# A change to a kernel

A Trainium2 kernel in Tile. Each change is traced through the code before it is run; then its result is given, and at the end why.

## The inputs

From the reference program:

~~~python
D_MODEL = 1024
BATCH = 1
SEQ = 256
DEPTH = 2
N_A = DEPTH // 2
N_B = DEPTH - N_A
N_META = 16
POOL_WINDOWS = (2, 4, 8, 16)
N_POOL_GROUPS = len(POOL_WINDOWS)
POOL_GROUP_DIM = D_MODEL // N_POOL_GROUPS
MAX_WINDOW = max(POOL_WINDOWS)
N_HEADS = 8
QK_NOPE_DIM = 128
QK_ROPE_DIM = 64
V_HEAD_DIM = 128
Q_LORA_RANK = 384
KV_LORA_RANK = 256
ROPE_THETA = 10000.0
ATTN_SCALE = (QK_NOPE_DIM + QK_ROPE_DIM) ** -0.5
Q_BLOCK = 128
N_EXPERT_GROUPS = 4
EXPERTS_PER_GROUP = 8
N_EXPERTS = N_EXPERT_GROUPS * EXPERTS_PER_GROUP
TOP_K_IN_GROUP = 2
D_EXPERT = 256
MOE_GROUP_ROWS = 256
RMS_EPS = 1e-6
NEG_INF = -1e30
D_FF = 2816
NORM_EPS = 1e-6
NSA_HEADS = 8
NSA_KV_HEADS = 2
NSA_GROUP = NSA_HEADS // NSA_KV_HEADS
NSA_HEAD_DIM = 64
CMP_BLOCK = 32
CMP_STRIDE = 16
SEL_BLOCK = 64
SEL_TOPK = 16
WINDOW = 512
FORCE_SCORE = 1e4
SSD_HEADS = 16
SSD_HEAD_DIM = 64
SSD_D_INNER = SSD_HEADS * SSD_HEAD_DIM
SSD_GROUPS = 2
SSD_STATE = 128
SSD_CONV = 4
SSD_CHUNK = 128
SSD_NORM_EPS = 1e-5
def setup_inputs(seed=0):
    out = dict(first_inputs(seed))
    for name, value in second_inputs(seed + 1).items():
        if name != "x":
            out[name + "_2"] = value
    return out
def setup_inputs(seed=0):
    import zlib
    import numpy as np
    out = dict(_drawn_inputs(seed))
    spreads = {}
    factors = {'b_q_norm': 3.362,
     'router_g_bias': 3.202,
     'a_cmp_pe_k_2': 191.128,
     'a_cmp_pe_v_2': 8.0,
     'c_w1_2': 8.0,
     'c_w2_2': 8.0,
     'c_ln_b_2': 5.739,
     'c_k_k_2': 7.438}
    for name, (base, spread) in spreads.items():
        noise = np.random.default_rng([zlib.crc32(name.encode()), seed]).standard_normal(out[name].shape)
        drawn = base * np.exp(spread * noise) if base else spread * noise
        out[name] = __import__('jax').numpy.asarray(drawn.astype(out[name].dtype))
    for name, factor in factors.items():
        out[name] = (out[name] * factor).astype(out[name].dtype)
    return out
~~~

## The kernel

This version passes the check below. Parts that the changes do not touch are left out, as marked.

~~~python
import math
from contextlib import ExitStack, contextmanager
import numpy as np
import concourse.bass as bass
import concourse.tile as tile
from concourse import mybir
F32 = mybir.dt.float32
R32 = mybir.dt.float32r
BF16 = mybir.dt.bfloat16
I32 = mybir.dt.int32
AF = mybir.ActivationFunctionType
OP = mybir.AluOpType
AX = mybir.AxisListType
PSUM = bass.MemoryType.PSUM
P = 128
D = 1024
S = 256
NM = 16
L = S + NM
KD = D // P
NE = 32
CAP = 32
NG = NE // 4
NF = 22
NEG = -1e30
def blocks(w):
# ... lines 27 to 32 stand in the diff
        out.append(np.ascontiguousarray(b[i:i + 16].transpose(1, 0, 2)).reshape(-1))
    return np.concatenate(out)
def pad_cols(w, n):
    return np.concatenate([w, np.zeros((w.shape[0], n - w.shape[1]), w.dtype)], 1)
def cols(v):
    v = np.asarray(v).reshape(-1)
    return v.reshape(-1, P).T
VECS1 = [("a_norm", 8), ("a_scale", 8), ("kv_norm", 8), ("kv_lat", 2), ("b_norm", 8), ("q_norm", 3),
         ("ffn0", 8), ("ffn1", 8)]
TAB = [("ident", 128), ("pcol", 8)]
# ... lines 43 to 49 stand in the diff
XT = 8
WINDOWS = (2, 4, 8, 16)
def offsets(spec):
    out, o = {}, 0
    for n, k in spec:
# ... lines 55 to 57 left out
def tables():
    i = np.arange(P)
    inv = 10000.0 ** (-np.arange(0, 64, 2, dtype=np.float32) / np.float32(64))
    ang = np.arange(L, dtype=np.float32)[:, None] * inv.astype(np.float32)[None, :]
# ... lines 62 to 66 left out
    t = {
        "ident": np.eye(P),
        "mask": np.where(np.arange(L)[None, :] - 144 <= i[:, None], 0.0, NEG),
# ... lines 70 to 74 left out
    t["cmask"] = ok.reshape(P, 32)
    t["cadd"] = np.where(ok, 0.0, NEG).reshape(P, 32)
    t["upto"] = i[:, None] <= i[None, :]
    t["after"] = i[:, None] > i[None, :]
    same = (i[:, None] // 64) == (i[None, :] // 64)
# ... lines 80 to 85 left out
    return {name: np.concatenate([t[n].astype(np.float32) for n, _ in tab], 1)
            for name, tab in (("tab", TAB), ("taba", TABA), ("tabm", TABM), ("tabr", TABR))}
def bands():
    s, t = np.arange(L)[:, None], np.arange(L)[None, :]
    out = []
    for o, n, m in ((0, P, 144), (P, P, 144), (2 * P, 16, 16)):
# ... lines 92 to 94 left out
        out.append(pad_rows(b.reshape(n, -1), P))
    out.append((np.arange(P)[:, None] < np.arange(P)[None, :]).astype(np.float32))
    return np.ascontiguousarray(np.concatenate(out, 1))
def fm(a):
    n, d = a.shape
    return np.ascontiguousarray(a.T.reshape(d // P, P, n).transpose(1, 0, 2))
def pack1(a):
# ... lines 102 to 105 left out
    v = [a["a_norm"][0], a["a_scale"][0], a["kv_norm"], a["kv_lat_norm"], a["b_norm"][0], a["b_q_norm"][0],
# ... lines 107 to 110 left out
    o["a_w"] = np.ascontiguousarray(a["a_w"][0].reshape(4, 2, P, 256).transpose(2, 0, 1, 3)).reshape(-1)
    r = np.concatenate([a["router_g"], a["router_e"]], 2)
    o["wr"] = np.ascontiguousarray(r.reshape(2, KD, P, 36).transpose(2, 0, 1, 3))
    o["br"] = np.concatenate([a["router_g_bias"], a["router_e_bias"]], 1)
    gu = np.concatenate([a["w_gate"], a["w_up"]], 3).reshape(2, NG, 4, 2, 4, P, 512)
# ... lines 116 to 125 stand in the diff
        o[f"w_o{g}"] = blocks(a["b_w_o"][0][512 * g:512 * g + 512])
    return o
VECS2 = [("final", 8)] + [(f"n{l}{i}", 8) for l in range(2) for i in range(6)] + [
    ("conv", 48), ("convb", 12), ("dskip", 8), ("ssdn", 8), ("mu", 48), ("w0", 8), ("a0", 8), ("kk", 8), ("ka", 8),
    ("rk", 8), ("lnb", 8)]
def ffn_gu(g, u):
    K, M = g.shape
    b = np.stack([w.reshape(K // P, P, M // P, P).transpose(2, 0, 1, 3) for w in (g, u)], 1)
    return tiles(b.reshape(-1, P, P))
def rows_major(w):
    K, M = w.shape
    return np.ascontiguousarray(w.reshape(-1, 2048 // M, P, M).transpose(0, 2, 1, 3)).reshape(-1)
def pad_rows(w, n):
    return np.concatenate([w, np.zeros((n - w.shape[0], w.shape[1]), w.dtype)], 0)
def pack2(a):
    o = {}
    for l in range(2):
        for f in (1, 2):
            o[f"gu{l}{f}"] = ffn_gu(a[f"ffn{f}_w_gate_2"][l], a[f"ffn{f}_w_up_2"][l])
            o[f"dn{l}{f}"] = blocks(a[f"ffn{f}_w_down_2"][l])
# ... lines 146 to 151 left out
    gd = pad_cols(np.concatenate([pad_cols(w[:, 1280:z0], 32), w[:, d0:]], 1), P)
# ... lines 153 to 155 left out
    o["w_in"] = blocks(np.concatenate([gd] + xz + [kv[0], kv[2], kv[4], kv[1], kv[3], kv[5], w[:, hq]], 1))
    wo = a["ab_w_out_2"][0]
    o["w_outs"] = blocks(wo[512:])
    o["w_outa"] = blocks(wo[hq])
    o["pw1"] = np.ascontiguousarray(np.stack([a[f"a_cmp_w1_{n}_2"][0].reshape(16, P, 64).transpose(1, 0, 2)
                                              for n in "kv"], 1)).reshape(-1)
    o["pw2"] = np.ascontiguousarray(np.stack([a[f"a_cmp_w2_{n}_2"][0] for n in "kv"], 1))
    o["ppe"] = np.ascontiguousarray(np.stack([a[f"a_cmp_pe_{n}_2"][0].reshape(16, P).T for n in "kv"], 1))
# ... lines 164 to 173 left out
    o["cw_k"] = blocks(a["c_w_k_2"][0])
    o["cw_r"] = rows_major(a["c_w_r_2"][0])
    o["cw_v"] = np.ascontiguousarray(a["c_w_v_2"][0].reshape(KD, P, 4, S).transpose(2, 1, 0, 3)).reshape(-1)
    wo = a["c_w_o_2"][0]
    o["cw_o0"], o["cw_o1"] = blocks(wo[:512]), blocks(wo[512:])
    o["cwa1"] = rows_major(np.concatenate([pad_cols(a[f"c_{n}1_2"][0], 128) for n in "wa"], 1))
    o["cg1"] = rows_major(pad_cols(a["c_g1_2"][0], 256))
    o["cwa2"] = np.concatenate([pad_rows(a[f"c_{n}2_2"][0], 128) for n in "wa"], 1).reshape(-1)
    o["cg2"] = blocks(pad_rows(a["c_g2_2"][0], 256))
# ... lines 183 to 185 left out
def setup(tc, st, I):
    c = Ctx()
    c.tc, c.nc, c.I = tc, tc.nc, I
    nc = c.nc
    c.cst = st.enter_context(tc.tile_pool(name="cst", bufs=1))
    c.ps = st.enter_context(tc.tile_pool(name="ps", bufs=1, space=PSUM))
# ... lines 192 to 195 left out
    c.eps6 = c.cst.tile([P, 1], F32, name="eps6")
    nc.vector.memset(c.eps6, 1e-6)
    c.t = {}
    c.places, c.place = [], 0
    c.halves, c.half = [], 0
# ... lines 201 to 209 left out
def wtile(c):
    c.place += 1
    p, tag = c.places[c.place % len(c.places)]
    return p.tile([P, 2048], F32, tag=tag, name="w")
def table(c, pool, name, spec):
    c.t.update(vecs(c, name, spec, pool))
def vecs(c, name, spec, pool):
    off, n = offsets(spec)
    t = pool.tile([P, n], F32, name=name)
    c.nc.sync.dma_start(t, c.I[name])
    return {k: t[:, o:o + w] for k, (o, w) in off.items()}
def bank(c):
    c.n += 1
    c.turn += 1
    i = c.rot[c.turn % len(c.rot)]
    return c.ps.tile([P, 512], F32, tag=f"ps{i}", name=f"p{c.n}")
@contextmanager
def kept(c, n):
    rot, out = c.rot, []
    for i in rot[-n:]:
# ... lines 230 to 232 left out
        out.append(f)
# ... lines 234 to 236 left out
def weave(source, most):
    live, now, n = [], 0.0, 0
    while True:
        while len(live) < most:
            g = source()
            if g is None:
                break
            live.append([now, n, g])
# ... lines 245 to 250 left out
        if y is None:
# ... lines 252 to 255 left out
def wload(c, name, i, n=2048):
    t = wtile(c)
    a = c.I[name]
    c.nc.sync.dma_start(t[:, :n], bass.AP(tensor=a.tensor, offset=a.offset + i * P * 2048, ap=[[n, P], [1, n]]))
    return t
@contextmanager
def halves(c, n):
    with c.tc.tile_pool(name=f"hl{c.n}", bufs=1, side="right") as p:
        old = c.halves
        c.halves = old + [(p, len(old) + i) for i in range(n)]
        yield
        c.halves = old
def split(c, w, o, n=1024, place=None):
    if place is None:
        c.half += 1
        place = c.half
    p, i = c.halves[place % len(c.halves)]
    h = p.tile([P, 1024], R32, tag=f"wh{i}", name="wh")
    l = p.tile([P, 1024], R32, tag=f"wl{i}", name="wl")
    c.last = [c.nc.scalar.activation(h[:, :n], w[:, o:o + n], AF.Copy),
              c.nc.vector.tensor_tensor(l[:, :n], w[:, o:o + n], h[:, :n], op=OP.subtract)]
    return h, l
def mm3(c, out, wh, wl, ah, al, start, stop):
    mm = c.nc.tensor.matmul
    mm(out, wh, ah, start=start, stop=False, skip_group_check=True)
# ... lines 281 to 288 stand in the diff
    def part(self, i, place=None):
        if i not in self.p:
            if i and i - 1 not in self.p:
                self.part(i - 1)
            if i % 2 == 0:
                self.w = wload(self.c, self.name, i // 2, min(16, self.nb - 8 * i) * P)
            if self.free and place is None:
                n, more = -(-self.nb // 8), len(self.c.halves) - self.free
                if i >= n - more:
                    place = self.free + i - (n - more)
                elif i >= n - more - self.free:
                    place = i - (n - more - self.free)
            with ExitStack() as st:
                for b in self.behind:
                    st.enter_context(self.c.tc.issue_after(b.ins))
                self.p[i] = split(self.c, self.w, i % 2 * 1024, min(8, self.nb - 8 * i) * P, place)
            self.behind = self.c.last
        return self.p[i]
    def ahead(self, n):
        c, old = self.c, self.c.places
        c.places = old[:BASE]
        for i in range(n):
# ... lines 311 to 330 stand in the diff
    for m in range(M):
        p = bank(c)
        with ExitStack() as st:
            if then and m == M - 1:
                d.part((M * K - 1) // 8)
                then.ahead(AHEAD)
                for i in c.last:
                    st.enter_context(c.tc.issue_after(i.ins))
            d.col(m, p[:, :N], src)
            evac(m, p[:, :N])
        if late and m:
            late(m - 1)
        if fill:
            fill(m)
    if late:
        late(M - 1)
def toks(N):
    return [(t, t * P, min(P, N - t * P)) for t in range(-(-N // P))]
def rows_rstd(c, pool, xs, n, out):
    nc = c.nc
    s = pool.tile([P, 2], F32, name="ss", bufs=3)
    for i, x in enumerate(xs):
        junk = pool.tile([P, 1024], F32, name="junk")
        nc.scalar.activation(junk[:n, :x.shape[-1]], x, AF.Square, accum_out=s[:n, i:i + 1])
    if len(xs) > 1:
        nc.vector.tensor_tensor(s[:n, :1], s[:n, :1], s[:n, 1:], op=OP.add)
    nc.scalar.activation(out, s[:n, :1], AF.Sqrt, bias=c.eps6[:n], scale=1.0 / D)
    nc.vector.reciprocal(out, out)
def spread(c, pool, p, tk, dim, eps):
    nc = c.nc
    col = pool.tile([P, len(tk)], F32, name="col", bufs=2)
    for n in sorted({n for _, _, n in tk}):
        t = [i for i, _, w in tk if w == n]
# ... lines 364 to 370 left out
def rstd(c, pool, x, K, N, dim, eps, name="rs"):
    nc = c.nc
    tk = toks(N)
    p = bank(c)
    for k in range(K):
        sq = pool.tile([P, N], F32, name="sq" + name, bufs=2)
        nc.scalar.activation(sq, x(k), AF.Square)
        for t, o, n in tk:
            nc.tensor.matmul(p[:n, t:t + 1], sq[:, o:o + n], c.ones[:, :1], start=k == 0 and t == 0,
                             stop=k == K - 1, skip_group_check=True)
    r = pool.tile([P, N], F32, name=name)
    nc.scalar.activation(r, spread(c, pool, p, tk, dim, eps)[:, :N], AF.Copy)
    return r
class Squares:
    def __init__(self, c, pool, K, name="sum"):
        self.c, self.pool, self.K, self.name, self.k = c, pool, K, name, 0
# ... lines 387 to 409 stand in the diff
def parts(c, h, l, x, scale=None):
    nc = c.nc
    if scale is None:
        nc.scalar.activation(h, x, AF.Copy)
        nc.vector.tensor_tensor(l, x, h, op=OP.subtract)
    else:
        nc.scalar.activation(h, x, AF.Copy, scale=scale)
        nc.vector.scalar_tensor_tensor(l, x, scale, h, op0=OP.mult, op1=OP.subtract)
def pool_mixer(c, x, v):
    nc, tc = c.nc, c.tc
    tk = toks(L)
    with ExitStack() as st:
        st.enter_context(halves(c, 2))
        p = st.enter_context(tc.tile_pool(name="pm", bufs=1))
        w = wload(c, "a_w", 0)
        xt = p.tile([P, 3, D], F32, name="xt")
        for t, o, n in tk:
            nc.sync.dma_start(xt[:n, t], c.I["h0t"][o:o + n])
        band = p.tile([P, 4 * 304 + P], F32, name="band")
        nc.sync.dma_start(band, c.I["band"])
        nc.gpsimd.tensor_copy(c.bef, band[:, 4 * 304:])
        c.late()
        xh = p.tile([P, KD, L], R32, name="xh")
        xl = p.tile([P, KD, L], R32, name="xl")
        for k in range(KD):
            parts(c, xh[:, k], xl[:, k], x[:, k], v["a_norm"][:, k:k + 1])
        wp = [split(c, w, o) for o in (0, 1024)]
# ... lines 437 to 439 left out
        z = p.tile([P, 3, D], F32, name="z", bufs=2)
        for u in range(2):
            for t, o, n in tk:
                q = bank(c)
                for j in range(2):
                    g = 2 * u + j
                    for k in range(2):
                        a = slice(j * 512 + k * 256, j * 512 + k * 256 + 256)
                        mm3(c, q[:n, j * 256:j * 256 + 256], xh[:, 2 * g + k, o:o + n], xl[:, 2 * g + k, o:o + n],
# ... lines 449 to 453 left out
        for m in range(KD):
            q = bank(c)
            for t, o, n in tk:
                r = min(144, L - o)
                b = t * 576 + m // 2 * r
                nc.tensor.matmul(q[:, o:o + r], z[:n, t, m * P:m * P + P], band[:n, b:b + r], start=t == 0, stop=t == 2,
                                 skip_group_check=True)
            nc.vector.scalar_tensor_tensor(x[:, m], q[:, :L], v["a_scale"][:, m:m + 1], x[:, m], op0=OP.mult,
                                           op1=OP.add)
def first_of(c, p, out, cand, T, n):
# ... lines 464 to 468 left out
    nc.vector.tensor_reduce(m, k, axis=AX.X, op=OP.min)
    nc.vector.tensor_tensor(out, k, m[:, :, None].to_broadcast([P, T, n]), op=OP.is_equal)
def slots(c, q, tok, sl, rank, E1, E2):
    nc = c.nc
    T = len(tok)
    u = q.tile([P, T, NE], F32, name="su")
    w = q.tile([P, 2, T, NE], F32, name="sw")
    io = c.slot[:, None, :NE].to_broadcast([P, T, NE])
    nc.vector.tensor_scalar(u, rank, float(CAP), 16384.0, op0=OP.is_ge, op1=OP.mult)
    nc.vector.tensor_tensor(u, u, rank, op=OP.add)
    nc.vector.scalar_tensor_tensor(u, io, float(CAP), u, op0=OP.mult, op1=OP.add)
# ... lines 480 to 486 stand in the diff
    with ExitStack() as st:
        st.enter_context(ring(c, MORE[layer]))
        p = st.enter_context(tc.tile_pool(name="moe", bufs=1))
        br = c.br[:, layer]
        hh = p.tile([P, T, D], R32, name="hh")
        hl = p.tile([P, T, D], R32, name="hlo")
        rows = p.tile([P, 4, N], F32, name="rows")
# ... lines 494 to 498 left out
        with ExitStack() as s2:
            q = s2.enter_context(tc.tile_pool(name="route", bufs=1))
# ... lines 501 to 503 left out
            xt = q.tile([P, T, D], F32, name="xt")
# ... lines 505 to 507 left out
            for h in range(2):
# ... lines 509 to 512 left out
                for k in range(4 * h, 4 * h + 4):
                    for t, o, n in tok:
                        nc.tensor.matmul(pl[:n, t * 36:t * 36 + 36], x[:, k, o:o + n], c.wr[:, k],
                                         start=k == 0 and t == 0, stop=k == KD - 1, skip_group_check=True)
# ... lines 517 to 530 left out
            nc.vector.tensor_reduce(gm, g, axis=AX.X, op=OP.max)
# ... lines 532 to 544 left out
            for i, E in enumerate((E1, E2)):
                m = q.tile([P, T], F32, name=f"m{i}")
                nc.vector.tensor_reduce(m, em, axis=AX.X, op=OP.max)
# ... lines 548 to 551 left out
                mx.append(m)
# ... lines 553 to 576 left out
        def experts(lp):
            G = 256
            for gg in range(NG // 2):
                if gg:
                    nc.vector.tensor_scalar(sl[:, :2], sl[:, :2], -float(G), None, op0=OP.add)
                Sm = lp.tile([P, T, G], R32, name="Sm", bufs=2)
# ... lines 583 to 589 left out
                for k in range(KD):
                    xT.append(lp.tile([P, G], F32, name="xT", bufs=XT))
                    pg = bank(c)
                    for t, o, n in tok:
                        for i, hx in enumerate((hh, hl)):
                            nc.tensor.matmul(pg[:, :G], hx[:n, t, k * P:k * P + P], Sm[:n, t],
                                             start=t == 0 and i == 0, stop=t == T - 1 and i == 1)
                    gk = gain[:, k:k + 1]
# ... lines 598 to 603 left out
                for g in (2 * gg, 2 * gg + 1):
                    so = g % 2 * P
                    po = bank(c)
                    for hf in range(2):
                        ws = [moe_tile(c, layer, g, hf * 4 + j) for j in range(4)]
# ... lines 609 to 621 left out
                    ws = [moe_tile(c, layer, g, 8 + j) for j in range(4)]
                    y = [lp.tile([P, 512], F32, name="y", bufs=3) for _ in range(2)]
                    for nh in range(2):
                        py = bank(c)
                        for f in range(2):
                            for j in range(4):
                                nc.tensor.matmul(py[32 * j:32 * j + 32], hT[:, f, 32 * j:32 * j + 32],
                                                 ws[j][:, f * D + nh * 512:f * D + nh * 512 + 512], start=f == 0,
# ... lines 630 to 634 left out
                    sc = lp.tile([P, N], F32, name="sc", bufs=2)
                    s1 = lp.tile([P, N], F32, name="sc1")
                    pc = c.t["pcol"][:, g:g + 1]
                    for i, o in enumerate((s1, sc)):
                        nc.vector.scalar_tensor_tensor(o, rows[:, i], pc, rows[:, 2 + i], op0=OP.is_equal, op1=OP.mult)
                    nc.vector.tensor_tensor(sc, sc, s1, op=OP.add)
                    for k in range(KD):
                        pz = bank(c)
                        nc.tensor.matmul(pz[:, :N], y[k // 4][:, k % 4 * P:k % 4 * P + P], sc, start=True, stop=True)
                        nc.vector.tensor_tensor(x[:, k], x[:, k], pz[:, :N], op=OP.add)
# ... lines 645 to 647 left out
        for t, o, n in tok:
            nc.tensor.matmul(pcn[:, :NE], c.onb[:n], Eb[:n, t], start=t == 0, stop=t == T - 1)
        nc.vector.tensor_reduce(cnt[:, 0, :1], pcn[:, :NE], axis=AX.X, op=OP.max)
        nc.vector.tensor_scalar(cnt[:, 1, :8], c.slot[:, 1:9], float(CAP), cnt[:, 0, :1], op0=OP.mult, op1=OP.is_lt)
        nc.vector.tensor_reduce(cnt[:, 0, 1:2], cnt[:, 1, :8], axis=AX.X, op=OP.add)
# ... lines 653 to 658 stand in the diff
                beyond = lp.tile([P, T, NE], F32, name="beyond")
                nc.vector.tensor_scalar(rank, rank, -float(CAP), None, op0=OP.add)
                nc.vector.tensor_scalar(beyond, rank, 0.0, 65536.0, op0=OP.is_lt, op1=OP.mult)
                nc.vector.tensor_tensor(rank, rank, beyond, op=OP.add)
                slots(c, lp, tok, sl, rank, E1, E2)
            with tc.tile_pool(name="exq", bufs=1) as lp:
                experts(lp)
def moe_tile(c, layer, g, j):
    t = wtile(c)
    c.nc.sync.dma_start(t, c.I["moe"][layer, g, j])
    return t
def rope(c, p, out, raw, N, o, rows=P, name="rp"):
    nc = c.nc
    pr = bank(c)
    nc.tensor.matmul(pr[:rows, :N], c.t["rot"][:rows, :rows], raw[:rows], start=True, stop=True)
    t = p.tile([P, N], F32, name=name)
    nc.vector.tensor_tensor(t[:rows], pr[:rows, :N], c.t["sin"][:rows, o:o + N], op=OP.mult)
    nc.vector.tensor_tensor(out, raw[:rows], c.t["cos"][:rows, o:o + N], op=OP.mult)
    nc.vector.tensor_tensor(out, out, t[:rows], op=OP.add)
def softmax(c, p, s, ps, n, mask, scale):
    nc = c.nc
    nc.vector.scalar_tensor_tensor(s[:, :n], ps, scale, mask, op0=OP.mult, op1=OP.add)
    m = p.tile([P, 2], F32, name="smx", bufs=4)
    nc.vector.tensor_reduce(m[:, :1], s[:, :n], axis=AX.X, op=OP.max, negate=True)
# ... lines 683 to 694 stand in the diff
        kn = p.tile([P, H, L], F32, name="kn")
        kr = p.tile([P, L], F32, name="kr")
        vt = p.tile([P, 3, D], F32, name="vt")
        qr = p.tile([P, 4, S], F32, name="qr")
# ... lines 699 to 724 stand in the diff
            for k in range(2):
# ... lines 726 to 733 stand in the diff
                                               op1=OP.mult)
                parts(c, qh[:, k], ql[:, k], cq[:, k])
            dense(c, "w_uk", 2, H, L, lambda k: (lh[:, k], ll[:, k]),
                  lambda m, ps: nc.scalar.activation(kn[:, m], ps, AF.Copy))
            wf = wload(c, "w_uv", 0)
            hl = [split(c, wf, k * D) for k in range(2)]
            for t, o, n in toks(L):
                for nh in range(2):
                    pv = bank(c)
                    a = slice(nh * 512, nh * 512 + 512)
                    for k in range(2):
# ... lines 745 to 747 left out
                        else:
                            nc.tensor.matmul(pv[:n], lat[:, k, o:o + n], wf[:, k * D + nh * 512:k * D + nh * 512 + 512],
                                             start=k == 0, stop=k == 1)
                    nc.scalar.activation(vt[:n, t, nh * 512:nh * 512 + 512], pv[:n], AF.Copy)
        with tc.tile_pool(name="att", bufs=1) as q:
            oh = q.tile([P, H, S], R32, name="oh")
            ol = q.tile([P, H, S], R32, name="ol")
            qn = q.tile([P, H, S], F32, name="qn")
            have = {"q": 0, "o": 0}
            def queries():
                uq = Dense(c, "w_uq", 3, 12)
                src = lambda k: (qh[:, k], ql[:, k])
                late = None
                for m in range(12):
                    ps = bank(c)
                    uq.col(m, ps[:, :S], src)
# ... lines 764 to 766 left out
                    if m < 4:
                        t = q.tile([P, S], F32, name="qrr", bufs=2)
                        nc.scalar.activation(t, ps[:, :S], AF.Copy)
                        late = lambda m=m, t=t: rope(c, q, qr[:, m], t, S, NM, name="qrp")
# ... lines 771 to 774 left out
            def out(g):
                d = Dense(c, f"w_o{g}", 4, KD)
                for m in range(KD):
                    ps = bank(c)[:, :S]
                    d.col(m, ps, lambda k: (oh[:, 4 * g + k], ol[:, 4 * g + k]))
                    nc.vector.tensor_tensor(x[:, m, NM:], x[:, m, NM:], ps, op=OP.add)
                    yield 1.3, 0
            def head(hd):
# ... lines 783 to 786 left out
                for b in range(2):
                    n = NM + P + b * P
# ... lines 789 to 791 left out
                    nc.tensor.matmul(ps[:, :n], qr[rh, hd // 2, qs], kr[rh, :n], start=False, stop=True)
                    s = q.tile([P, L], F32, name="s", bufs=6)
                    softmax(c, q, s, ps[:, :n], n, c.t["mask"][:, L - n:], scale)
                    sc.append(s)
# ... lines 796 to 798 left out
                for b in range(2):
                    n = NM + P + b * P
# ... lines 801 to 807 left out
                    nc.vector.tensor_copy(pT[:NM, full, qs], pt[:NM, full * P:full * P + P])
# ... lines 809 to 813 left out
                nc.tensor.matmul(po[:, :P], vt[:NM, 1, vs], pT[:NM, 1, :P], start=False, stop=False)
                nc.tensor.matmul(po[:, P:S], vt[:, 1, vs], pT[:, 1, P:], start=False, stop=False)
                nc.tensor.matmul(po[:, P:S], vt[:NM, 2, vs], pT[:NM, 2, P:], start=False, stop=True)
                parts(c, oh[:, hd], ol[:, hd], po[:, :S])
# ... lines 818 to 829 left out
class Final:
    def __init__(self, c, x, gain):
        self.c, self.x, self.gain, self.stack = c, x, gain, ExitStack()
        p = self.stack.enter_context(c.tc.tile_pool(name="fin", bufs=1, side="right"))
        self.r = rstd(c, p, lambda k: x[:, k], KD, S, D, c.eps6)
    def chunk(self, k):
        pin(self.c, self.c.nc.vector.scalar_tensor_tensor(self.x[:, k], self.x[:, k], self.gain[:, k:k + 1], self.r,
# ... lines 837 to 839 left out
def router(c, layer, gain):
    c.nc.sync.dma_start(c.wr, c.I["wr"][:, layer])
    c.nc.gpsimd.tensor_tensor(c.wr, c.wr, gain[:, :, None].to_broadcast([P, KD, 36]), op=OP.mult)
def block1(c, upto=9):
    nc = c.nc
    with ExitStack() as st:
        st.enter_context(ring(c, 12 - BASE))
        p = st.enter_context(c.tc.tile_pool(name="b1", bufs=1))
        x = c.cst.tile([P, KD, L], F32, name="x")
        v = vecs(c, "vec1", VECS1, p)
        for k in range(0, KD, 2):
            nc.sync.dma_start(x[:, k:k + 2], c.I["h0"][:, k:k + 2])
# ... lines 852 to 856 left out
        c.slot = p.tile([P, 256], F32, name="slot")
        nc.gpsimd.iota(c.slot, pattern=[[1, 256]], base=0, channel_multiplier=0, allow_small_or_imprecise_dtypes=True)
        def late():
            table(c, c.cst, "tab", TAB)
            c.ident = c.t["ident"]
            router(c, 0, v["ffn0"])
            b = c.I["br"]
# ... lines 864 to 873 stand in the diff
def second(c, st):
    p = st.enter_context(c.tc.tile_pool(name="b2", bufs=1))
    v = vecs(c, "vec2", VECS2, p)
    st.enter_context(halves(c, AHEAD))
    return v
class Normed:
    def __init__(self, c, x, gain, coef):
        self.c, self.x, self.stack, self.r = c, x, ExitStack(), None
        nc = c.nc
        self.p = p = self.stack.enter_context(c.tc.tile_pool(name=f"nrm{c.n}", bufs=1, side="right"))
        self.g = p.tile([P, KD], F32, name="pg")
        nc.vector.tensor_scalar(self.g, gain, coef, None, op0=OP.mult)
        self.h = p.tile([P, KD, S], F32, name="h")
        self.sq = Squares(c, p, KD)
    def add(self, m, ps):
        nc = self.c.nc
        self.sq.add(ps)
        nc.vector.tensor_scalar(self.h[:, m], ps, self.g[:, m:m + 1], None, op0=OP.mult)
        if m == KD - 2:
            s = self.p.tile([P, 1], F32, name="pre")
            pin(self.c, nc.scalar.activation(s, self.c.eps6, AF.Sqrt))
    def chunk(self, k):
        nc, p, x = self.c.nc, self.p, self.x
        if self.r is None:
            self.r = self.sq.done(p)
# ... lines 899 to 903 left out
class Normal:
    def __init__(self, c, p, x, gain, prev, d):
        self.c, self.p, self.x = c, p, x
        self.h = p.tile([P, KD, S], R32, name="xh")
        self.l = p.tile([P, KD, S], R32, name="xl")
        self.sq = Squares(c, p, KD, "xs")
        low = None
        for k in range(KD):
            a = prev.chunk(k)
            g = gain[:, k:k + 1]
            h, l = self.h[:, k], self.l[:, k]
            i = pin(c, c.nc.scalar.activation(h, x[:, k], AF.Copy, scale=g))
            if low:
                j = low()
                if k == BEHIND:
                    d.behind = [i, j]
            low = lambda h=h, l=l, k=k, g=g: pin(c, c.nc.vector.scalar_tensor_tensor(l, x[:, k], g, h, op0=OP.mult,
                                                                                  op1=OP.subtract))
        low()
        with ExitStack() as st:
            for n in (a, i):
                if n is not None:
                    st.enter_context(c.tc.issue_after(n.ins))
            for k in range(KD):
                self.sq.add(x[:, k])
        prev.close()
    def __call__(self, k):
        return self.h[:, k], self.l[:, k]
    def rstd(self):
        r = self.p.tile([P, S], F32, name="rx")
        self.c.nc.scalar.activation(r, self.sq.done(self.p)[:, :S], AF.Copy)
        return r
def ffn(c, x, prev, d, wdn, gpre, gpost, then=None):
    nc, tc = c.nc, c.tc
    with ExitStack() as st:
        st.enter_context(ring(c, 6 - BASE))
        p = st.enter_context(tc.tile_pool(name="ffn", bufs=1))
        ah = p.tile([P, NF, S], R32, name="ah")
        al = p.tile([P, NF, S], R32, name="al")
        q = st.enter_context(tc.tile_pool(name="ffx", bufs=1))
        src = Normal(c, q, x, gpre, prev, d)
# ... lines 945 to 968 left out
def silu_half(c, p, out, xh, shape, name="th"):
    t = p.tile(shape, F32, name=name, bufs=2)
    c.nc.scalar.activation(t, xh, AF.Tanh)
    c.nc.vector.scalar_tensor_tensor(out, t, 1.0, xh, op0=OP.add, op1=OP.mult)
# ... lines 973 to 975 left out
def nsa_ssd(c, x, prev, v, d, then=None):
    nc, tc = c.nc, c.tc
    with ExitStack() as st:
# ... lines 979 to 996 left out
        with ExitStack() as s1:
            q = s1.enter_context(tc.tile_pool(name="win", bufs=1))
            src = Normal(c, q, x, v["n02"], prev, d)
# ... lines 1000 to 1002 left out
            w2 = q.tile([P, 2, 64], F32, name="w2")
# ... lines 1004 to 1013 left out
            def ev(kind, j, ps):
                r = R[0]
                if kind == "x":
                    xb = q.tile([P, 3 + S], F32, name="xb", bufs=2)
                    nc.gpsimd.memset(xb[:, :3], 0.0)
                    nc.vector.tensor_tensor(xb[:, 3:], ps, r, op=OP.mult)
                    y = q.tile([P, S], F32, name="cy", bufs=3)
                    nc.scalar.activation(y, xb[:, 3:], AF.Identity, scale=cw[:, 36 + j:37 + j], bias=cw[:, 48 + j:49 + j])
                    for u in range(3):
                        nc.vector.scalar_tensor_tensor(y, xb[:, u:u + S], cw[:, 12 * u + j:12 * u + j + 1], y,
                                                       op0=OP.mult, op1=OP.add)
                    silu_half(c, q, xc[:, j], y, [P, S])
                elif kind == "z":
                    y = q.tile([P, S], F32, name="cy", bufs=3)
                    nc.vector.scalar_tensor_tensor(y, ps, 0.5, r, op0=OP.mult, op1=OP.mult)
                    silu_half(c, q, zs[:, j], y, [P, S])
                else:
                    t = q.tile([P, S], F32, name="raw", bufs=3)
                    nc.vector.tensor_tensor(t, ps, r, op=OP.mult)
                    if kind == "gd":
                        return lambda: tokens(t, 48, gdt)
                    if kind == "q" or kind == "k" and j:
                        return lambda: rope(c, q, qf[:, j] if kind == "q" else kf[:, j - 1], t, S, 0)
                    if kind == "k":
                        kcv[0] = q.tile([P, S], F32, name="kc")
                        return lambda: rope(c, q, kcv[0], t, S, 0)
                    if j:
                        return lambda: tokens(t, P, vt[:, :, j - 1])
                    kcv[1] = q.tile([P, S], F32, name="vc")
                    nc.gpsimd.tensor_copy(kcv[1], t)
            def cols(a, b):
                late = None
                n = 0
                for m in range(a, b):
                    if m == 0:
                        two, one = bank(c), bank(c)
                        outs = [two[:, :S], two[:, S:], one[:, :S]]
# ... lines 1051 to 1114 left out
        with ExitStack() as s1:
# ... lines 1116 to 1118 left out
            part = q.tile([P, KD, S], F32, name="part")
# ... lines 1120 to 1127 left out
            def ev(m, ps):
                nc.vector.tensor_tensor(part[:, m], part[:, m], ps, op=OP.add)
                h.add(m, part[:, m])
            dense(c, "w_outa", 4, KD, S, lambda k: (mh[:, k], ml[:, k]), ev, then=then)
    return h
def nsa(c, q, qf, kf, vt, gdt, kcm, vcm, oh, ol):
# ... lines 1134 to 1223 left out
    def first():
        yield from compressed(0)
        yield from compressed(1)
        yield from heads(0)
        yield from heads(2)
# ... lines 1229 to 1237 left out
    nc.scalar.dma_start(rowv, bass.AP(tensor=d.tensor, offset=d.offset, ap=[[0, P], [16, 2], [1, 16]]))
# ... lines 1239 to 1257 left out
        nc.tensor.matmul(pc[:, k * H:k * H + H], c.t["upto"], da[:, k], start=True, stop=True)
# ... lines 1259 to 1261 left out
    nc.tensor.matmul(pc[:, :H], c.t["after"], da[:, 0], start=True, stop=True)
# ... lines 1263 to 1300 left out
                    nc.tensor.matmul(pr[:, j * P:j * P + P], da[:, k, h:h + 1].to_broadcast([P, P]), c.t["upto"],
                                     start=True, stop=True)
# ... lines 1303 to 1347 left out
def rwkv(c, x, prev, v, d, then=None):
    nc, tc = c.nc, c.tc
    NP = KD
    with ExitStack() as st:
        p = st.enter_context(tc.tile_pool(name="rw", bufs=1))
        KR = p.tile([P, NP, 4, 2, 64], F32, name="KR")
# ... lines 1354 to 1362 left out
        T = p.tile([P, 32, 32], F32, name="T32")
        def xs():
            return [[p.tile([P, S], R32, name="xs", tag=f"xs{i}", bufs=NP) for i in range(2)] for _ in range(NP)]
        table(c, p, "tabr", TABR)
        ps = bank(c)
# ... lines 1368 to 1381 left out
        with tc.tile_pool(name="rec", bufs=3) as q:
            part = rwkv_rec(c, p, q, v, xv, hg, KR, bb, kt, Vt, gg, bon, dc, inv, T, o, result)
        h = Normed(c, x, v["n13"], 1.0)
        def ev(m, ps):
            nc.vector.tensor_tensor(part[m], part[m], ps, op=OP.add)
            h.add(m, part[m])
# ... lines 1388 to 1390 left out
def rwkv_in(c, p, q, x, r, v, d, KR, bb, kt, ld, dc, inv, T, xs):
    nc = c.nc
    NP = KD
    four = lambda t: t.rearrange("p (c n) -> p c n", c=4)
    half = [slice(0, 64), slice(64, 128)]
# ... lines 1396 to 1402 left out
    nc.scalar.dma_start(w0, bass.AP(tensor=w0d.tensor, offset=w0d.offset, ap=[[0, P], [1, D]]))
# ... lines 1404 to 1426 left out
    sq = {}
    rn = q.tile([P, 2, NP, 2], F32, name="rn")
    with kept(c, 3) as keep:
        stat, low, lowg = [f() for f in keep]
        def ev(m, ps):
            nc.scalar.activation(kt[m], ps, AF.Copy)
            nc.scalar.activation(KR[:, m, :, 0], four(ps), AF.Copy, scale=v["kk"][:, m:m + 1])
            sq[m] = temp("ksq")
            nc.scalar.activation(sq[m], ps, AF.Square, scale=v["kk"][:, m:m + 1])
# ... lines 1436 to 1444 left out
        outs = [b2[:, :S], b2[:, S:], b1[:, :S]]
# ... lines 1446 to 1484 left out
        ps = bank(c)[:, :S]
        nc.tensor.matmul(ps, w2[:, D + m * P:D + m * P + P], ha, start=True, stop=True)
        t, r = temp("th"), temp("ka")
        nc.scalar.activation(t, ps, AF.Tanh, scale=0.5, bias=sc[:, m:m + 1])
# ... lines 1489 to 1514 left out
    at = inv[:, 0]
# ... lines 1516 to 1527 left out
    with kept(c, 4) as keep:
        pr = [f() for f in keep]
        outs = [pr[m // 2][:, m % 2 * S:m % 2 * S + S] for m in range(NP)]
# ... lines 1531 to 1572 left out
def rwkv_rec(c, p, q, v, xv, hg, KR, bb, kt, Vt, gg, bon, dc, inv, T, outs, result):
    nc = c.nc
    NP, NC = KD, 4
    four = lambda t: t.rearrange("p (c n) -> p c n", c=NC)
    half = [slice(0, 64), slice(64, 128)]
# ... lines 1578 to 1587 left out
    w2 = None
    part = []
    def values(i, t, wait):
        ps = room()
        ts = slice(t * P, t * P + P)
        for k in range(KD):
            a, b = d.part(2 * i + k // 4)
# ... lines 1595 to 1598 left out
        for u, s in enumerate(half):
            for g in range(2):
                nc.scalar.activation(Vt[half[1 - g], 2 * i:2 * i + 2, 2 * t + u],
                                     ps[s].rearrange("p (m g i) -> p g m i", m=2, g=2)[:, g], AF.Copy)
        have["v"] += t
    def bonus(n):
        ps = bank(c)
# ... lines 1606 to 1612 left out
        for u, s in enumerate(half):
            for g in range(2):
                nc.vector.tensor_copy(
                    bon[half[1 - g], 4 * n:4 * n + 4].rearrange("p m (t u) -> p u t m", u=2)[:, u],
                    ps[s, :16].rearrange("p (t m g) -> p g t m", t=2, m=4)[:, g])
    def gate(m):
        ps = room()
# ... lines 1620 to 1622 left out
    def outer(m, wait):
        ps = room()
        for k in range(4):
            mm3(c, ps, *e.block(m, k), *outs[k], k == 0, k == 3)
            if k % 2:
                yield 0.65, wait
        part.append(p.tile([P, S], F32, name="part", tag="xs0", bufs=NP))
        nc.scalar.activation(part[m], ps, AF.Copy)
    e = Dense(c, "cw_o0", 4, KD)
    def fill():
# ... lines 1633 to 1639 left out
        w2 = wload(c, "cg2", 0)
# ... lines 1641 to 1647 left out
        while not all(k in outs for k in range(4)):
# ... lines 1649 to 1652 left out
    def pair(m):
        while 2 * have["v"] <= m:
            yield 0, 0.5
        bk = q.tile([P, NC, 2, 64], F32, name="bk")
        W1 = q.tile([P, NC, 2, 2, 64], F32, name="W1")
        X = q.tile([P, NC, 2, 64], F32, name="X")
        for h, s, o in heads:
            nc.scalar.activation(bk[s, :, h], four(bb[m][s]), AF.Copy)
# ... lines 1661 to 1667 stand in the diff
            pg = bank(c)
            for j in range(NC):
                nc.tensor.matmul(pg[:, j * P:j * P + P], bk[s, j].rearrange("p i n -> p (i n)"),
                                 KR[s, m, j].rearrange("p e n -> p (e n)"), start=True, stop=True)
            pg = pg.rearrange("p (j e t) -> p j e t", j=NC, e=2)
            nc.vector.tensor_tensor(G[s], pg[s], sub(0)[s], op=OP.mult)
            last[:] = [nc.vector.tensor_tensor(W1[o, :, h], pg[o], sub(1)[o], op=OP.mult)]
# ... lines 1675 to 1686 left out
        for i in (1, 0):
            t = q.tile([P, NC, 2, 32], F32, name=f"D{i}", bufs=2)
            nc.gpsimd.tensor_tensor(t, inv[:, i, :, 4 * m:4 * m + 4].rearrange("p t c -> p c t")[:, :, None].to_broadcast([P, NC, 2, 32]),
                                    c.t["uind"][:, None, :, None].to_broadcast([P, NC, 2, 32]), op=OP.mult)
            D2.append(t.rearrange("p c u t -> p c (u t)"))
# ... lines 1692 to 1707 left out
        py = banks[m % 3]()
        SD = None
        for j in range(NC):
            pr = bank(c)
            for h, s, o in heads:
                nc.tensor.matmul(pr[s, :64], W1[:, j, h, 0], X[:, j, h], start=True, stop=True)
                nc.tensor.matmul(py[o, 64 * j:64 * j + 64], W1[:, j, h, 1], X[:, j, h], start=j == 0, stop=False,
                                 skip_group_check=True)
# ... lines 1716 to 1721 left out
            nc.vector.tensor_copy(X[half[0], j, 0], pu[half[0], :64])
            nc.scalar.activation(X[half[1], j, 1], pu[half[1], :64], AF.Copy)
            yield 0.2, 0.8
            if j < NC - 1:
                pz = bank(c)
                for h, s, o in heads:
                    nc.tensor.matmul(pz[s, :64], BK[:, h, j], X[:, j, h], start=True, stop=True)
                new = q.tile([P, 64], F32, name="SD")
                for h, s, o in heads:
                    ST = X[s, j + 1, h]
# ... lines 1732 to 1738 left out
            for h, s, o in heads:
                nc.tensor.matmul(py[o, 64 * j:64 * j + 64], G[s, j, 1], X[s, j, h], start=False, stop=True,
                                 skip_group_check=True)
# ... lines 1742 to 1778 left out
        py = yield from pair(m)
        now["pairs"] -= 1
        done.append(norm(m, py))
    last = []
# ... lines 1783 to 1847 left out
~~~

## The check

Each version is built for the chip and then run in the instruction-level simulator with its race detector on. The run must end, and the outputs must be finite and agree with the reference within bounds. A version can fail by a data race, a semaphore race, a deadlock, NaN or inf, wrong values, a read of memory that it has not written, or a refusal by the build. The simulator fills memory that was never written with NaN and refuses most reads of bytes that still belong to an earlier tile. Tile gives a tile its slot at its first write; tiles of one tag take their slots in the order in which the code first writes them, while other ready work may be reordered; a deadlock over slots is found when the kernel is built.

## Change 1, to the kernel above

~~~diff
--- before.py
+++ after.py
@@ -27,6 +27,9 @@
     K, M = w.shape
     b = w.reshape(K // P, P, M // P, P).transpose(2, 0, 1, 3).reshape(-1, P, P)
     return tiles(b)
+def row_blocks(w):
+    K, M = w.shape
+    return tiles(w.reshape(K // P, P, M // P, P).transpose(0, 2, 1, 3).reshape(-1, P, P))
 def tiles(b):
     out = []
     for i in range(0, len(b), 16):
@@ -43,7 +46,7 @@
 TABA = [("mask", L), ("cos", L), ("sin", L), ("rot", 128)]
 TABM = [("cmask", 32), ("cadd", 32), ("upto", 128), ("after", 128)]
 TABR = [("gm", 256), ("gq", 256), ("uind", 2), ("hind", 2)]
-MORE = (5, 6)
+MORE = (4, 6)
 AHEAD = 3
 BASE = 4
 BEHIND = 5
@@ -116,10 +119,10 @@
     gu = gu.transpose(0, 1, 3, 2, 5, 4, 6).reshape(2, NG, 8, P, 2048)
     dn = a["w_down"].reshape(2, NG, 4, 2, P, D).transpose(0, 1, 2, 4, 3, 5).reshape(2, NG, 4, P, 2048)
     o["moe"] = np.concatenate([gu, dn], 2)
-    o["w_dkv"] = blocks(pad_cols(a["w_dkv"], 384))
+    o["w_dkv"] = row_blocks(pad_cols(a["w_dkv"], 384))
     o["w_uk"] = blocks(a["w_uk"].reshape(256, 1024))
     o["w_uv"] = np.ascontiguousarray(a["w_uv"].reshape(2, P, 1024).transpose(1, 0, 2)).reshape(-1)
-    o["w_dq"] = blocks(a["b_w_dq"][0])
+    o["w_dq"] = row_blocks(a["b_w_dq"][0])
     uq = a["b_w_uq"][0]
     o["w_uq"] = blocks(np.concatenate([uq[:, :, P:].reshape(384, 512), uq[:, :, :P].reshape(384, 1024)], 1))
     for g in range(2):
@@ -281,8 +284,9 @@
     mm(out, wh, al, start=False, stop=False, skip_group_check=True)
     mm(out, wl, ah, start=False, stop=stop, skip_group_check=True)
 class Dense:
-    def __init__(self, c, name, K, M, free=None):
+    def __init__(self, c, name, K, M, free=None, rows=False):
         self.c, self.name, self.K, self.nb, self.free = c, name, K, K * M, free
+        self.rows = rows and M
         self.w = None
         self.p = {}
         self.behind = []
@@ -311,20 +315,20 @@
             self.part(i, i)
         c.places = old
     def block(self, m, k):
-        b = m * self.K + k
+        b = k * self.rows + m if self.rows else m * self.K + k
         h, l = self.part(b // 8)
         o = b % 8 * P
         return h[:, o:o + P], l[:, o:o + P]
     def col(self, m, out, src):
         for k in range(self.K):
             mm3(self.c, out, *self.block(m, k), *src(k), k == 0, k == self.K - 1)
-    def first(self, outs, src):
+    def first(self, outs, src, two=2):
         mm = self.c.nc.tensor.matmul
         for k in range(self.K):
             h, l = src(k)
             for i in range(3):
                 for m, out in enumerate(outs):
-                    mm(out, self.block(m, k)[i == 1], l if i == 2 else h, start=k == 0 and i == 0 and m % 2 == 0,
+                    mm(out, self.block(m, k)[i == 1], l if i == 2 else h, start=k == 0 and i == 0 and m % two == 0,
                        stop=k == self.K - 1 and i == 2, skip_group_check=True)
 def dense(c, name, K, M, N, src, evac, late=None, fill=None, then=None):
     d = Dense(c, name, K, M, then and AHEAD)
@@ -387,23 +391,23 @@
     def add(self, x):
         c, nc = self.c, self.c.nc
         self.k += 1
-        if self.k in (1, self.K):
-            sq = self.pool.tile([P, S], F32, name=f"{self.name}{self.k}")
-            if self.k == 1:
-                self.acc = sq
+        if self.k == 1:
+            sq = self.pool.tile([P, S], F32, name=f"{self.name}1")
+            self.sums = [sq]
         else:
-            sq = self.pool.tile([P, S], F32, name=self.name, bufs=2)
+            sq = self.pool.tile([P, S], F32, name=self.name, bufs=3)
         nc.scalar.activation(sq, x, AF.Square)
-        if 1 < self.k < self.K:
-            nc.gpsimd.tensor_tensor(self.acc, self.acc, sq, op=OP.add)
-        self.last = sq
+        if 1 < self.k < self.K - 1:
+            nc.gpsimd.tensor_tensor(self.sums[0], self.sums[0], sq, op=OP.add)
+        elif self.k > 1:
+            self.sums.append(sq)
     def done(self, pool):
         c, nc = self.c, self.c.nc
         p = bank(c)
-        for i, sq in enumerate((self.acc, self.last)):
+        for i, sq in enumerate(self.sums):
             for t in range(2):
                 nc.tensor.matmul(p[:, t:t + 1], sq[:, t * P:t * P + P], c.ones[:, :1], start=i == 0 and t == 0,
-                                 stop=i == 1, skip_group_check=True)
+                                 stop=i == 2, skip_group_check=True)
         return spread(c, pool, p, toks(S), D, c.eps6)
 def pin(c, i):
     return c.tc.keep_in_program_order(i)
@@ -480,7 +484,7 @@
     for i, E in enumerate((E1, E2)):
         nc.vector.tensor_tensor(w[:, i], u, E, op=OP.mult)
     nc.vector.tensor_reduce(sl[:, :2], w, axis=AX.X, op=OP.add)
-def moe(c, x, N, layer, gain):
+def moe(c, x, N, layer, gain, then=None):
     nc, tc = c.nc, c.tc
     tok = toks(N)
     T = len(tok)
@@ -653,6 +657,8 @@
         nc.vector.tensor_copy(nr, cnt[:, 0, 1:2])
         with tc.tile_pool(name="exp", bufs=1) as lp:
             experts(lp)
+        if then:
+            then()
         more = nc.values_load(nr[:1, :1], min_val=0, max_val=8)
         with tc.For_i(0, more, 1):
             with tc.tile_pool(name="exs", bufs=1) as lp:
@@ -683,12 +689,12 @@
     nc.scalar.activation(s[:, :n], s[:, :n], AF.Exp, bias=m[:, :1], accum_out=m[:, 1:2])
     nc.vector.reciprocal(m[:, 1:2], m[:, 1:2])
     nc.gpsimd.tensor_scalar(s[:, :n], s[:, :n], m[:, 1:2], None, op0=OP.mult)
-def mla(c, x, v):
+def mla(c, x, v, d):
     nc, tc = c.nc, c.tc
     H = 8
     scale = 192.0 ** -0.5
     with ExitStack() as st:
-        st.enter_context(halves(c, 2))
+        st.enter_context(halves(c, 1))
         p = st.enter_context(tc.tile_pool(name="mla", bufs=1))
         table(c, p, "taba", TABA)
         router(c, 1, v["ffn1"])
@@ -699,26 +705,25 @@
         qh = p.tile([P, 3, S], R32, name="qh")
         ql = p.tile([P, 3, S], R32, name="ql")
         with tc.tile_pool(name="proj", bufs=1) as q:
-            xh = q.tile([P, KD, L], R32, tag="xh", name="xh")
-            xl = q.tile([P, KD, L], R32, tag="xl", name="xl")
-            for k in range(KD):
-                parts(c, xh[:, k], xl[:, k], x[:, k], v["kv_norm"][:, k:k + 1])
-            r = rstd(c, q, lambda k: x[:, k], KD, L, D, c.eps6)
+            def two(x, gain, n):
+                out = []
+                for k in range(KD):
+                    out.append([q.tile([P, L], R32, name=i, bufs=KD)[:, :n] for i in ("xh", "xl")])
+                    parts(c, *out[k], x[:, k], gain[:, k:k + 1])
+                return out
             lat = q.tile([P, 2, L], F32, name="lat")
             cq = q.tile([P, 3, S], F32, name="cq")
-            def ev(m, ps):
-                if m < 2:
-                    nc.vector.tensor_tensor(lat[:, m], ps, r, op=OP.mult)
-                else:
-                    t = q.tile([P, L], F32, name="krr")
-                    nc.vector.tensor_tensor(t[:64], ps[:64], r[:64], op=OP.mult)
-                    rope(c, q, kr[:64], t, L, 0, 64, name="krp")
-                    nc.scalar.dma_start(kr[64:], kr[:64])
-            dense(c, "w_dkv", KD, 3, L, lambda k: (xh[:, k], xl[:, k]), ev)
-            yh = q.tile([P, KD, L], R32, tag="xh", name="yh")
-            yl = q.tile([P, KD, L], R32, tag="xl", name="yl")
-            for k in range(KD):
-                parts(c, yh[:, k, :S], yl[:, k, :S], x[:, k, NM:], v["b_norm"][:, k:k + 1])
+            xs = two(x, v["kv_norm"], L)
+            for i in (1, 2):
+                d.part(i, i % 2)
+            ps = [bank(c)[:, :L] for _ in range(3)]
+            d.first(ps, lambda k: xs[k], 1)
+            r = rstd(c, q, lambda k: x[:, k], KD, L, D, c.eps6)
+            ys = two(x[:, :, NM:], v["b_norm"], S)
+            for m in range(2):
+                nc.vector.tensor_tensor(lat[:, m], ps[m], r, op=OP.mult)
+            t = q.tile([P, L], F32, name="krr")
+            nc.vector.tensor_tensor(t[:64], ps[2][:64], r[:64], op=OP.mult)
             r2 = rstd(c, q, lambda k: lat[:, k], 2, L, 256, c.eps6, name="r2")
             lh = q.tile([P, 2, L], R32, name="lh")
             ll = q.tile([P, 2, L], R32, name="ll")
@@ -726,8 +731,14 @@
                 nc.vector.scalar_tensor_tensor(lat[:, k], lat[:, k], v["kv_lat"][:, k:k + 1], r2, op0=OP.mult,
                                                op1=OP.mult)
                 parts(c, lh[:, k], ll[:, k], lat[:, k])
-            dense(c, "w_dq", KD, 3, S, lambda k: (yh[:, k, :S], yl[:, k, :S]),
-                  lambda m, ps: nc.vector.tensor_tensor(cq[:, m], ps, r[:, NM:], op=OP.mult))
+            d = Dense(c, "w_dq", KD, 3, rows=True)
+            b = bank(c)
+            ps = [b[:, :S], b[:, S:], bank(c)[:, :S]]
+            d.first(ps, lambda k: ys[k])
+            rope(c, q, kr[:64], t, L, 0, 64, name="krp")
+            nc.scalar.dma_start(kr[64:], kr[:64])
+            for m in range(3):
+                nc.vector.tensor_tensor(cq[:, m], ps[m], r[:, NM:], op=OP.mult)
             r3 = rstd(c, q, lambda k: cq[:, k], 3, S, 384, c.eps6, name="r3")
             for k in range(3):
                 nc.vector.scalar_tensor_tensor(cq[:, k], cq[:, k], v["q_norm"][:, k:k + 1], r3, op0=OP.mult,
@@ -864,10 +875,12 @@
             nc.sync.dma_start(c.br, bass.AP(tensor=b.tensor, offset=b.offset, ap=[[0, P], [36, 2], [1, 36]]))
         c.late = late
         pool_mixer(c, x, v)
-        if upto > 1:
-            moe(c, x, L, 0, v["ffn0"])
-        if upto > 2:
-            mla(c, x, v)
+        with halves(c, 1):
+            d = Dense(c, "w_dkv", KD, 3, rows=True)
+            if upto > 1:
+                moe(c, x, L, 0, v["ffn0"], lambda: d.part(0, 0))
+            if upto > 2:
+                mla(c, x, v, d)
         if upto > 3:
             moe(c, x[:, :, NM:], S, 1, v["ffn1"])
     return x
@@ -1661,7 +1674,7 @@
             nc.vector.tensor_copy(bk[s, :, 1 - h], four(kt[m][s]))
             nc.vector.tensor_copy(X[o, :, h], Vt[o, m])
             nc.scalar.activation(W1[s, :, h], KR[s, m], AF.Copy)
-            nc.gpsimd.memset(X[s, 0, h], 0.0)
+            nc.vector.memset(X[s, 0, h], 0.0)
         yield 0, 1.5
         G = q.tile([P, NC, 2, 64], F32, name="G")
         for h, s, o in heads:
~~~

### Trace

1. The hunks, in order.
   - `row_blocks` is new; `w_dkv` and `w_dq` are packed with it.
   - `MORE` goes from (5, 6) to (4, 6): one 8 KiB weight tile fewer in layer 0's MoE ring.
   - `Dense` gains `rows`, and `block` gains a second index formula.
   - `first` gains `two`, which sets which outputs carry `start`.
   - `Squares` keeps a list `sums` of three tiles; its rotating tag goes from 2 to 3 slots and tile `{name}{K}` disappears.
   - `moe` takes `then`, called after the first `experts` and before the `For_i`.
   - `mla` takes `d`; its own `halves` drops from 2 to 1. `xh`/`xl` become eight slots each, and both projections use `first`.
   - `block1` opens `halves(c, 1)` around the MoE and `mla`, builds `d`, and passes `lambda: d.part(0, 0)`.
   - One memset of `X[s, 0, h]` moves from `nc.gpsimd` to `nc.vector`.

2. Packing. `reshape(8, P, 3, P).transpose(0, 2, 1, 3)` gives blocks in order (k, m), so block number = 3k + m. `self.rows = rows and M` is 3, and `b = k * self.rows + m` matches: (m=0,k=0) is 0, (m=1,k=5) is 16, (m=2,k=7) is 23. There are 24 blocks, in a 16-block tile and an 8-block tile. `wload` for part 2 takes index 1 and n = `min(16, 24 - 16) * P` = 1024, at offset `1 * P * 2048`. This agrees with `tiles`, which cuts every 16 blocks.

3. `first` with `two=1`. Three outputs `bank(c)[:, :L]` are three separate banks of 272 fp32 columns (1088 B each, under 2 KiB). With `m % 1 == 0`, each gets `start` at k=0, i=0. The Trainium skill's page on PSUM says that the first matmul clears the bits of its whole bank, so one start per bank is right here. For `w_dq`, outputs 0 and 1 share a bank and `two=2` starts only 0 and 2. Output 1 finds its bits cleared and overwrites. Both are correct.

4. `Squares` with K = 8. k=1 makes `sums[0]`; k=2 to 6 satisfy `1 < k < 7` and are added on GpSimd; k=7 and k=8 are appended. `sums` has three tiles and `stop=i == 2` falls on the last. The rotating tag has seven tiles over three slots. The last two stay held until `done`, and no later write of that tag needs them. Space: one slot more and one named tile fewer, net zero. Sound.

5. The vector memset writes an SBUF fp32 tile on VectorE, beside `nc.vector.tensor_copy(X[o, :, h], ...)`, which writes the other partition half. Legal, and ordered by Tile's dependency tracking.

6. The half slots in `mla`. The outer `halves(c, 1)` gives place 0 and the inner one appends place 1. `d.part(0, 0)` fills place 0, `d.part(1, 1)` place 1, and `d.part(2, 0)` place 0 again, before `first` has been traced. Can part 2 wait for ever on part 0? Part 0 holds blocks 0 to 7, read in k=0 to 2 by TensorE. Those matmuls need `xs`, whose `parts` precede, and part 1 for block 8. None needs part 2, whose first block is 16 (k=5). The `issue_after` edges put part 2's split behind part 1's only. Part 0 is released after k=2 and then part 2 is written. No cycle here, since ready matmuls may go ahead of the waiting split.

7. The raw weight tile behind `d.part(0, 0)`. In `part`, `if i % 2 == 0: self.w = wload(...)` runs for i=0 and loads n = `min(16, 24) * P` = 2048 columns: blocks 0 to 15, which serve parts 0 and 1. Part 0 reads only `w[:, 0:1024]`. Part 1 does not reload: i=1 is odd, so it runs `split(self.c, self.w, 1 * 1024, ...)` on the same tile. That call is in `mla`, at `for i in (1, 2): d.part(i, i % 2)`, after `moe` has returned. So `self.w` has an accessor traced after the whole of `moe`.

8. Where does that tile sit? `wtile` does `c.place += 1` and takes `c.places[c.place % len(c.places)]`. `then()` runs inside `moe`, under `ring(c, MORE[layer])`, without the restriction `c.places = old[:BASE]` that `ahead` applies. The body of `ring` and the initial places are left out. If the rings add up as `12 - BASE` suggests, there are 4 + 8 + 4 = 16 places. One load for `a_w` and 96 for the first `experts` (4 passes of 2 groups, each 8 + 4 tiles) bring `c.place` to 97. The `w_dkv` load is then 98, and 98 mod 16 = 2: a base place, whose pool would outlive `moe`. An early closing of that pool is therefore not the likely fault.

9. Does anything claim that place before part 1 reads it? After `then()`, the `For_i` body is traced. It calls `experts(lp)` again, and so makes 96 more `moe_tile` loads, each through `wtile`. Over 16 places that is six rounds. Load 114 (114 mod 16 = 2) is the first with the same pool and tag as `self.w`. A different count would not help: 96 loads visit every place of a rotation of 16 to 18.

10. Can load 114 get its slot? If a tag has one slot, as a rotation over distinct (pool, tag) places indicates, load 114's first write waits for the release of the `w_dkv` tile. That release depends on all its accessors, part 1's two split instructions included: `c.nc.scalar.activation(h[:, :n], w[:, o:o + n], AF.Copy)` and the `tensor_tensor` subtract. Both stand after the loop.

11. Can the split be moved ahead of the loop? It is traced outside and after the `For_i`. Its destination also comes from the pool that `mla`'s `halves(c, 1)` opens after `moe` ends. That pool likely lies on bytes of the pools that the loop's body uses, so the loop body must be placed first, and the body waits on something placed after it. The slot wait closes on itself whatever trip count `more` takes at run time, because the body is scheduled at build. The earlier version had no such holder: `dense(c, "w_dkv", ...)` created and finished its loads inside `mla`.

12. Remaining places. `ys` reuses the eight slots of tags `xh` and `xl`; each waits for the `first` matmuls on `xs`, which precede it. `ps` is read into `lat` and `t` before the `w_dq` banks are taken. For `w_dq`, part 2 is first asked for at block 16 (k=5), after all reads of part 0 at k ≤ 2, so its two places rotate cleanly. `kr[:64]` is written by `rope` before the DMA to `kr[64:]`. In layer 0's MoE the extra half pair (8 KiB) is paid for by the ring tile removed.

13. Weighing. The index arithmetic, accumulation flags and square sums hold. The one fault is the `w_dkv` tile loaded before the loop, with part 1's read after it, while the loop's 96 weight loads rotate through its single slot. It does not depend on timing. The unseen body of `ring` leaves some doubt over slot counts and over a closed-pool refusal instead. The forecast is a slot deadlock found at build.

Verdict before the run: it deadlocks (chance of passing: 10 in 100).

### Result

The version deadlocked.

~~~text
DeadlockException: Deadlock detected!
Tile w_2033 (needed by I-1777, BassTileLoopBlock from kernel.py::663) is waiting for a slot of tag 'w2' of pool 'ring0' (bufs=1); all of that tag's slots are held by w_1757.
If the tiles on a line above must be live at the same time, raise bufs= for their tag or give some of them another tag.
  line 1854, in kernel: with tile.TileContext(nc) as tc:
~~~

## Trying a fix

Steps 7 to 11 found this. The message's w_1757 is the `w_dkv` tile and w_2033 one of the loop's weight loads, both on tag 'w2' of 'ring0', bufs=1. The repair leaves part 1 no pre-loop raw tile: `mla` reloads it, needing no further half slot during the MoE.

~~~diff
--- before.py
+++ after.py
@@ -715,4 +715,5 @@
             cq = q.tile([P, 3, S], F32, name="cq")
             xs = two(x, v["kv_norm"], L)
+            d.w = wload(c, d.name, 0)
             for i in (1, 2):
                 d.part(i, i % 2)
~~~

The tile that `then` loads is now read only by part 0's two split instructions, which stand before the loop, so its slot comes free. Part 1 reads the same blocks 0 to 15 from a fresh 2048-column tile. No pool grows; one more load moves the later rotation by one place. Left over are part 1's `issue_after` edges to instructions before the loop, and bank or half-slot waits in the new `mla` that the deadlock may have hidden. Chance of passing: 80 in 100.

The patched version passed the check.

The run confirms that part 1's use of the pre-loop tile was the fault, in the build and the simulator; the patched version was not run on a chip. The patch cures it and keeps part 0 ahead of the loop. It gives up the early load of part 1's half: columns 1024 to 2047 are loaded before the loop and never read. "Part 1 reads the same blocks 0 to 15" is false: it splits blocks 8 to 15.

## Why change 1 failed

Tile releases a slot only after every accessor of its tile, and a dynamic loop is placed as one unit. A raw tile loaded before the loop must therefore have its last reader placed before the loop too, if the body writes another tile of the same single-slot tag. Before the change `dense(c, "w_dkv", ...)` made and finished its loads inside `mla`, after the loop. The build found this while ordering instructions, so no program came out of it.

The trace in hindsight. The forecast was right. Steps 7 to 11 decided it. The 98 mod 16 = 2 of step 8 rested on the left-out `ring` and initial places, and step 10 guessed one slot per tag; the message fits both. It also settles step 13's doubt: the build stopped on a slot wait, not on a closed pool. Step 6's early `d.part(2, 0)` stays in the patched version, which passed, so that call brings no deadlock there.

To carry over. When a load is moved ahead of a dynamic loop, list every later reader of that tile, including the second half of a shared load; if tiles with a reader that cannot be placed ahead of the loop hold every slot of a tag, here a single slot, and the loop's body writes another tile of that tag, the build deadlocks.
